# A change to a kernel

A Trainium2 kernel in Tile for eight cores. Each change is traced through the code before it is run; then its result is given, and at the end why.

## The inputs

From the reference program:

~~~python
D_MODEL = 1024
BATCH = 1
SEQ = 1024
DEPTH = 1
DEC_BATCH = 1
DEC_SEQ = 512
PAST_LEN = 128
MIX_WIDTH = D_MODEL
MLA_HEADS = 8
QK_NOPE = 64
QK_ROPE = 32
V_HEAD = 64
MLA_WIDTH = MLA_HEADS * V_HEAD
Q_LORA = 256
KV_LORA = 256
FNET_GROUPS = 4
FNET_WIDTH = MIX_WIDTH - MLA_WIDTH
FNET_GROUP_DIM = FNET_WIDTH // FNET_GROUPS
IN_COLS = Q_LORA + KV_LORA + QK_ROPE + FNET_WIDTH
D_FF = 2816
CONV_W = 3
ROPE_THETA = 10000.0
RMS_EPS = 1e-6
Q_BLOCK = 128
ATTN_SCALE = 1.0 / math.sqrt(QK_NOPE + QK_ROPE)
kernel_name = "hybrid_mla_fnet_convffn_encoder"
_drawn_inputs = setup_float32
def setup_float32(seed: int = 0) -> dict:
    key = jax.random.key(0)
    ks = jax.random.split(key, 20)
    f32 = jnp.float32
    def nrm(k, shape, fan_in):
        return jax.random.normal(k, shape, f32) * (fan_in ** -0.5)
    def gain(k, dim):
        return 1.0 + 0.02 * jax.random.normal(k, (DEPTH, dim), f32)
    return {
        "x_prompt": jax.random.normal(ks[0], (BATCH, SEQ, D_MODEL), f32),
        "x_sample": jax.random.normal(ks[1], (DEC_BATCH, DEC_SEQ, D_MODEL), f32),
        "g_pre_mix": gain(ks[2], D_MODEL),
        "w_in": nrm(ks[3], (DEPTH, D_MODEL, IN_COLS), D_MODEL),
        "g_q": gain(ks[4], Q_LORA),
        "w_uq": nrm(ks[5], (DEPTH, Q_LORA, MLA_HEADS * (QK_NOPE + QK_ROPE)), Q_LORA),
        "g_kv": gain(ks[6], KV_LORA),
        "w_ukv": nrm(ks[7], (DEPTH, KV_LORA, MLA_HEADS * (QK_NOPE + V_HEAD)), KV_LORA),
        "w_fnet": nrm(ks[8], (DEPTH, FNET_GROUPS, FNET_GROUP_DIM, FNET_GROUP_DIM), FNET_GROUP_DIM),
        "w_out": nrm(ks[9], (DEPTH, MIX_WIDTH, D_MODEL), MIX_WIDTH),
        "g_post_mix": gain(ks[10], D_MODEL),
        "g_pre_ffn": gain(ks[11], D_MODEL),
        "w_gate": nrm(ks[12], (DEPTH, D_MODEL, D_FF), D_MODEL),
        "w_up": nrm(ks[13], (DEPTH, D_MODEL, D_FF), D_MODEL),
        "conv_w": nrm(ks[14], (DEPTH, CONV_W, D_FF), CONV_W),
        "conv_b": 0.01 * jax.random.normal(ks[15], (DEPTH, D_FF), f32),
        "w_down": nrm(ks[16], (DEPTH, D_FF, D_MODEL), D_FF),
        "g_post_ffn": gain(ks[17], D_MODEL),
    }
def setup_float32(seed=0):
    import zlib
    import numpy as np
    out = dict(_drawn_inputs(seed))
    spreads = {}
    factors = {'g_pre_mix': 3.33,
     'g_q': 8.0,
     'g_kv': 8.0,
     'g_post_mix': 3.536,
     'g_pre_ffn': 3.388,
     'conv_b': 22.834,
     'g_post_ffn': 17.762}
    for name, (base, spread) in spreads.items():
        noise = np.random.default_rng([zlib.crc32(name.encode()), seed]).standard_normal(out[name].shape)
        drawn = base * np.exp(spread * noise) if base else spread * noise
        out[name] = __import__('jax').numpy.asarray(drawn.astype(out[name].dtype))
    for name, factor in factors.items():
        out[name] = (out[name] * factor).astype(out[name].dtype)
    return out
def setup_inputs():
    return {k: jnp.asarray(v).astype(jnp.bfloat16) for k, v in setup_float32(0).items()}
~~~

## The kernel

This version passes the check below.

~~~python
import math
import ml_dtypes
import numpy as np
import concourse.bass as bass
from concourse import mybir
from concourse.libnrt import PhysicalAddress, get_dma_mask_from_physical, logical_to_physical_core_id
BF = mybir.dt.bfloat16
FH = mybir.dt.float16
F32 = mybir.dt.float32
ALU = mybir.AluOpType
AF = mybir.ActivationFunctionType
AX = mybir.AxisListType
ALL = ("core_a", "core_b", "hbm")
GROUPS = [list(range(8))]
EPS = 1e-6
NF = 22
MSCALE = 256.0
def input_shard_spec():
    return {
        "x_prompt": (None, ALL, None),
        "x_sample": (None, ALL, None),
    }
def _tables():
    l = np.arange(128)
    a = 2 * np.pi * (np.outer(l, l) % 128) / 128
    sc = 1 / math.sqrt(128)
    ident = np.eye(128)
    cst = np.concatenate([ident, np.cos(a) * sc, -np.sin(a) * sc], 1).astype(np.float16)
    tp = np.zeros((8, 128, 8, 256), np.float16)
    ts = np.zeros((8, 128, 8, 128), np.float16)
    for r in range(8):
        k = np.arange(r * 128, r * 128 + 128)
        s = np.arange(1024).reshape(8, 128)
        a = 2 * np.pi * ((s[:, :, None] * k) % 1024) / 1024
        tp[r, :, :, :128] = (np.cos(a) / 32).transpose(1, 0, 2)
        tp[r, :, :, 128:] = (np.sin(a) / 32).transpose(1, 0, 2)
        k = np.arange(r * 64, r * 64 + 64)
        s = np.arange(512).reshape(8, 64)
        a = 2 * np.pi * ((s[:, :, None] * k) % 512) / 512
        for h in range(2):
            ts[r, h * 64 : h * 64 + 64, :, :64] = (np.cos(a) / math.sqrt(512)).transpose(1, 0, 2)
            ts[r, h * 64 : h * 64 + 64, :, 64:] = (np.sin(a) / math.sqrt(512)).transpose(1, 0, 2)
    tp = tp.reshape(8 * 128, 2048)
    ts = ts.reshape(8 * 128, 1024)
    pos = np.arange(1024, dtype=np.float32)
    inv = 10000.0 ** (-np.arange(0, 32, 2, dtype=np.float32) / 32)
    ang = (pos[:, None] * inv[None, :]).astype(np.float32).T
    c, s = np.cos(ang), np.sin(ang)
    rope = np.concatenate([c, c, -s, s], 0).astype(np.float16)
    rope = np.concatenate([np.concatenate([rope[:, r * 128 : r * 128 + 128], rope[:, r * 64 : r * 64 + 64]], 1) for r in range(8)], 0)
    j = np.arange(128)
    pair = (j[:, None] % 64 == j[None, :] % 64).astype(np.float32)
    return cst, tp, ts, rope, pair
def kernel(tc, ins, outs):
    nc = tc.nc
    cst, tp, ts, rope, pair = _tables()
    d_cst = nc.inline_tensor(cst, "t_cst")
    d_tp = nc.inline_tensor(tp, "t_tp")
    d_ts = nc.inline_tensor(ts, "t_ts")
    d_rope = nc.inline_tensor(rope, "t_rope")
    d_pair = nc.inline_tensor(pair, "t_pair")
    pid = nc.partition_id()
    V, S, G, T, Y = nc.vector, nc.scalar, nc.gpsimd, nc.tensor, nc.sync
    x_p, x_s = ins["x_prompt"][0], ins["x_sample"][0]
    w_in, w_out = ins["w_in"][0], ins["w_out"][0]
    SYNC = mybir.DependencyInfo(mybir.DependencyClass.Sync, mybir.DependencyReason.DATA)
    def after(a, b):
        tc.add_manual_dep(a.ins, b.ins.name, SYNC, reason="gate")
    PEE, ACE, DVE, PLE = mybir.EngineType.PE, mybir.EngineType.Activation, mybir.EngineType.DVE, mybir.EngineType.Pool
    with (
        tc.sbuf_pool(name="keep", bufs=1) as keep,
        tc.psum_pool(name="ps", bufs=1) as pp,
    ):
        def b1(name):
            return pp.tile([128, 512], F32, name=name, tag="b1", bufs=3)
        def b2(name):
            return pp.tile([128, 1024], F32, name=name, tag="b2", bufs=2)
        def bo(name):
            return pp.tile([128, 512], F32, name=name, tag="po", bufs=1)
        xr = keep.tile([128, 3, 512], BF, name="xr")
        gT = keep.tile([128, 108], F32, name="gT")
        gpm2 = keep.tile([128, 512], BF, name="gpm2")
        gpf2 = keep.tile([128, 512], BF, name="gpf2")
        cs = keep.tile([128, 384], FH, name="cs")
        pr = keep.tile([128, 128], F32, name="pr")
        eps = keep.tile([128, 1], F32, name="eps")
        ident = cs[:, 0:128]
        T9 = keep.tile([128, 9, 192], FH, name="T9")
        fT = keep.tile([128, 4, 192], FH, name="fT")
        x1 = keep.tile([128, 3, 512], F32, name="x1")
        h2 = keep.tile([128, 8, 196], FH, name="h2")
        hsend = keep.tile([128, 32], FH, name="hsend")
        hall = keep.tile([128, 10, 32], FH, name="hall")
        act = keep.tile([128, NF, 194], BF, name="act")
        wo = keep.tile([128, 8, 1024], BF, name="wo")
        wup = keep.tile([128, 8, 2816], BF, name="wup")
        scr = keep.tile([128, 1024], BF, name="scr")
        st = keep.tile([128, 32], F32, name="st")
        wz = keep.tile([128, 512], BF, name="wz")
        def rstd(dst, ssq, n, p=128):
            S.activation(dst, ssq, AF.Ln, scale=1.0 / n, bias=eps[0:p, :])
            S.activation(dst, dst, AF.Exp, scale=-0.5)
        def warm(n):
            d = bo("warm")
            for _ in range(n):
                T.matmul(d[:], wz[:, 0:128], wz[:], start=True, stop=True)
        with tc.sbuf_pool(name="early", bufs=1) as ea:
            xp = ea.tile([128, 1024], BF, name="xp")
            xs = ea.tile([64, 1024], BF, name="xs")
            win = ea.tile([128, 8, 1056], BF, name="win")
            gr = ea.tile([108, 128], BF, name="gr")
            wkr = ea.tile([128, 8, 64], BF, name="wkr")
            hT = ea.tile([128, 8, 192], FH, name="hT")
            lat = ea.tile([128, 4, 192], FH, name="lat")
            src = ea.tile([128, 8, 512], FH, name="src")
            rall = ea.tile([128, 8, 512], FH, name="rall")
            ub = ea.tile([128, 768], FH, name="ub")
            uall = ea.tile([128, 8, 768], FH, name="uall")
            tpt = ea.tile([128, 8, 256], FH, name="tpt")
            tst = ea.tile([128, 8, 128], FH, name="tst")
            rpo = ea.tile([128, 192], FH, name="rpo")
            wqn = wup[:, 0:2, 2048:2816]
            wqr = ea.tile([128, 2, 8, 64], BF, name="wqr")
            wkv = ea.tile([128, 2, 8, 128], BF, name="wkv")
            wf = ea.tile([128, 4, 128], BF, name="wf")
            M12 = ea.tile([128, 2, 512], FH, name="M12")
            qs = ea.tile([128, 512], FH, name="qs")
            ks = ea.tile([128, 512], FH, name="ks")
            va = ea.tile([128, 12, 65], FH, name="va")
            ones = ea.tile([128, 128], BF, name="ones")
            asrc = ea.tile([64, 8, 192], FH, name="asrc")
            GH = [ea.tile([128, 512], FH, name=f"GH{i}") for i in range(3)]
            sq = scr[:, 0:768].rearrange("p (a t) -> p a t", a=4)
            rsb = ea.tile([128, 2, 192], F32, name="rsb")
            xnp = ea.tile([128, 1024], FH, name="xnp")
            xns = ea.tile([64, 1024], FH, name="xns")
            idb = ea.tile([128, 128], BF, name="idb")
            gatet = ea.tile([128, 8], FH, name="gatet")
            rtk = ea.tile([128, 2, 192], FH, name="rtk")
            rtq = ea.tile([128, 8, 192], FH, name="rtq")
            w3 = w_in.rearrange("(k p) n -> p k n", p=128)
            Y.dma_start(out=xp[:], in_=x_p)
            Y.dma_start(out=xs[:], in_=x_s)
            off = 0
            offs = {}
            Y.dma_start(out=cs[:], in_=d_cst[:, :])
            for n, cnt in (("g_pre_mix", 8), ("g_q", 2), ("g_kv", 2), ("g_pre_ffn", 8), ("conv_b", 22)):
                (Y if n == "g_pre_mix" else G).dma_start(out=gr[off : off + cnt, :], in_=ins[n][0].rearrange("(r c) -> r c", c=128))
                offs[n] = off
                off += cnt
            G.dma_start(out=gr[off : off + 66, :], in_=ins["conv_w"][0].rearrange("j (r c) -> (j r) c", c=128))
            offs["conv_w"] = off
            Y.dma_start(out=win[:, :, 0:256], in_=w3[:, :, 0:256])
            Y.dma_start(out=win[:, :, 256:544], in_=w3[:, :, 256:544])
            Y.dma_start(out=rpo[64:128, :], in_=d_rope[bass.ds(pid * 64, 64), :])
            Y.dma_start(out=wqn, in_=ins["w_uq"][0].rearrange("(c p) n -> p c n", p=128))
            Y.dma_start(out=wkv[:].rearrange("p c h n -> p c (h n)"), in_=ins["w_ukv"][0].rearrange("(c p) n -> p c n", p=128))
            Y.dma_start(out=win[:, :, 544:1056], in_=w3[:, :, 544:1056])
            Y.dma_start(out=wf[:], in_=ins["w_fnet"][0].rearrange("g l d -> l g d"))
            Y.dma_start(out=tpt[:].rearrange("p r k -> p (r k)"), in_=d_tp[bass.ds(pid * 128, 128), :])
            Y.dma_start(out=wo[:, 0:4, :], in_=w_out.rearrange("(k p) n -> p k n", p=128)[:, 0:4, :])
            two = lambda t, a, b: t[a:b, :].rearrange("p (u c) -> p u c", u=2)[:, :, 0:384].rearrange("p u (h t) -> p u h t", h=2)
            uh = lambda a: a.rearrange("p (u h) t -> p u h t", u=2)
            with tc.manual_schedule(engines={PEE, ACE, DVE}):
                S.preload_act_table_set("natural_log_exp_and_others")
                V.memset(wz[:], 0.0)
                V.memset(eps[:], EPS)
                V.memset(ones[:], 1.0 / 256)
                V.memset(src[96:128, :, 0:192], 0.0)
                G.memset(src[96:128, :, 192:384], MSCALE)
                G.memset(va[:, :, 64:65], 1.0)
                G.memset(act[:, :, 128:130], 0.0)
                G.memset(hall[:], 0.0)
                warm(10)
                S.activation(scr[:], xp[:], AF.Square, accum_out=st[:, 0:1])
                rstd(st[:, 0:1], st[:, 0:1], 1024)
                V.scalar_tensor_tensor(xns[:], xs[:], 1.0, xs[:], ALU.mult, ALU.mult, accum_out=st[0:64, 1:2])
                rstd(st[0:64, 1:2], st[0:64, 1:2], 1024, 64)
                V.tensor_copy(idb[:], ident)
                gps = b1("gps")
                gpsb = gps[:].bitcast(BF)
                V.tensor_scalar(xnp[:], xp[:], st[:, 0:1], None, ALU.mult)
                V.tensor_scalar(xns[:], xs[:], st[0:64, 1:2], None, ALU.mult)
                T.transpose(gpsb[:, 0:8], gr[0:8, :], idb[0:8, 0:8])
                V.tensor_copy(gT[:, 0:8], gpsb[:, 0:8])
                for xn, P, c0 in ((xnp, 128, 0), (xns, 64, 128)):
                    tps = b1("tps")
                    tv = tps[:].bitcast(FH).rearrange("p (k t) -> p k t", k=8)[:, :, 0:P]
                    for k in range(8):
                        T.transpose(tv[:, k, :], xn[:, k * 128 : (k + 1) * 128], cs[0:P, 0:P])
                    if P == 128:
                        V.tensor_tensor(hT[:, :, 0:128], tv, gT[:, 0:8].unsqueeze(2).to_broadcast([128, 8, 128]), ALU.mult)
                    else:
                        for k in range(4):
                            S.activation(hT[:, k, 128:192], tv[:, k, :], AF.Copy, scale=gT[:, k : k + 1])
                        V.tensor_tensor(hT[:, 4:8, 128:192], tv[:, 4:8, :], gT[:, 4:8].unsqueeze(2).to_broadcast([128, 4, 64]), ALU.mult)
                warm(4)
                G.tensor_copy(wkr[:, :, 0:32], win[:, :, 512:544])
                G.tensor_copy(wkr[:, :, 32:48], win[:, :, 528:544])
                G.tensor_copy(wkr[:, :, 48:64], win[:, :, 512:528])
                wqv = wqn.rearrange("p c (h n) -> p c h n", h=8)
                for c in range(2):
                    G.tensor_copy(wqr[:, c, :, 0:32], wqv[:, c, :, 64:96])
                    G.tensor_copy(wqr[:, c, :, 32:48], wqv[:, c, :, 80:96])
                    G.tensor_copy(wqr[:, c, :, 48:64], wqv[:, c, :, 64:80])
                lps = {}
                def lat_mm(w, i):
                    if i == 0:
                        lps[w] = b1("pl")
                    for k in range(8):
                        T.matmul(lps[w][:, i * 192 : i * 192 + 192], win[:, k, (2 * w + i) * 128 : (2 * w + i) * 128 + 128],
                                 hT[:, k, :], start=k == 0, stop=k == 7)
                    if i == 1:
                        S.activation(sq[:, 2 * w : 2 * w + 2, :], lps[w][:, 0:384].rearrange("p (i t) -> p i t", i=2), AF.Square)
                def lat_norm(w):
                    ms = bo("ms")
                    for i in range(2):
                        T.matmul(ms[:, 0:192], ones[:], sq[:, 2 * w + i, :], start=i == 0, stop=i == 1)
                    rstd(rsb[:, w, :], ms[:, 0:192], 1)
                    for i in range(2):
                        V.scalar_tensor_tensor(lat[:, 2 * w + i, :], lps[w][:, i * 192 : i * 192 + 192],
                                               gT[:, 8 + 2 * w + i : 9 + 2 * w + i], rsb[:, w, :], ALU.mult, ALU.mult)
                def k_mm(hh):
                    pkk = b1("pkk")
                    for h in range(2):
                        for c in range(2):
                            T.matmul(pkk[0:64, h * 192 : h * 192 + 192], wkv[:, c, hh * 2 + h, 0:64], lat[:, 2 + c, :], start=c == 0, stop=c == 1)
                    S.activation(src[0:64, hh * 2 : hh * 2 + 2, 192:384], pkk[0:64, 0:384].rearrange("p (h t) -> p h t", h=2), AF.Copy)
                gps1 = b1("gps1")
                gps1b = gps1[:].bitcast(BF)
                T.transpose(gps1b[:, 0:12], gr[0:12, :], idb[0:12, 0:12])
                V.tensor_copy(gT[:, 8:12], gps1b[:, 8:12])
                lat_mm(0, 0)
                lat_mm(0, 1)
                lat_mm(1, 0)
                lat_norm(0)
                lat_mm(1, 1)
                pk = b1("pkr")
                for k in range(8):
                    T.matmul(pk[64:128, 0:192], wkr[:, k, :], hT[:, k, :], start=k == 0, stop=k == 7)
                V.tensor_tensor(rtk[64:128, 0, :], pk[64:128, 0:192], rpo[64:128, :], ALU.mult)
                V.tensor_tensor(rtk[64:96, 1, :], rtk[64:96, 0, :], rtk[96:128, 0, :], ALU.add)
                G.tensor_copy(src[64:96, :, 192:384], rtk[64:96, 1, :].unsqueeze(1).to_broadcast([32, 8, 192]))
                def q_mm(hh):
                    pq = b2("pq")
                    for h in range(2):
                        for c in range(2):
                            hd = hh * 2 + h
                            T.matmul(pq[0:64, h * 192 : h * 192 + 192], wqv[:, c, hd, 0:64], lat[:, c, :], start=c == 0, stop=c == 1)
                            T.matmul(pq[64:128, 512 + h * 192 : 704 + h * 192], wqr[:, c, hd, :], lat[:, c, :], start=c == 0, stop=c == 1)
                    sl = slice(hh * 2, hh * 2 + 2)
                    S.activation(src[0:64, sl, 0:192], pq[0:64, 0:384].rearrange("p (h t) -> p h t", h=2), AF.Copy)
                    V.tensor_tensor(rtq[64:128, sl, :], pq[64:128, 512:896].rearrange("p (h t) -> p h t", h=2),
                                    rpo[64:128, :].unsqueeze(1).to_broadcast([64, 2, 192]), ALU.mult)
                    if hh % 2:
                        s4 = slice(hh * 2 - 2, hh * 2 + 2)
                        V.tensor_tensor(src[64:96, s4, 0:192], rtq[64:96, s4, :], rtq[96:128, s4, :], ALU.add)
                lat_norm(1)
                q_mm(0)
                q_mm(1)
                k_mm(0)
                k_mm(1)
                q_mm(2)
                q_mm(3)
                pvp = bo("pvp")
                for c in range(2):
                    T.matmul(pvp[:].rearrange("p (h d) -> p h d", h=8), lat[:, 2 + c, 0:128], wkv[:, c, :, 64:128], start=c == 0, stop=c == 1)
                S.activation(src[:, :, 384:448], pvp[:].rearrange("p (h d) -> p h d", h=8), AF.Copy)
                k_mm(2)
                k_mm(3)
                pvs = b1("pvs")
                for c in range(2):
                    for h in range(2):
                        T.matmul(pvs[h * 64 : h * 64 + 64, :].rearrange("p (h d) -> p h d", h=8), lat[:, 2 + c, 128:192],
                                 wkv[:, c, :, 64:128], start=c == 0, stop=c == 1)
                S.activation(src[:, :, 448:512], pvs[:].rearrange("p (h d) -> p h d", h=8), AF.Copy)
                pu = b1("pu")
                pus = b1("pus")
                for k in range(8):
                    T.matmul(pu[:], hT[:, k, 0:128], win[:, k, 544:1056], start=k == 0, stop=k == 7)
                S.activation(ub[:, 0:512], pu[:], AF.Copy)
                for k in range(8):
                    for h in range(2):
                        T.matmul(pus[h * 64 : h * 64 + 64, 0:256], hT[:, k, 128:192],
                                 win[:, k, 544 + h * 256 : 800 + h * 256], start=k == 0, stop=k == 7)
                S.activation(ub[:, 512:768], pus[:, 0:256], AF.Copy)
                gps2 = b1("gps2")
                gps2b = gps2[:].bitcast(BF)
                T.transpose(gps2b[:, 0:108], gr[:], idb[0:108, 0:108])
                V.tensor_copy(gT[:, 12:108], gps2b[:, 12:108])
                warm(6)
            mx = ea.tile([128, 12], F32, name="mx")
            mh = ea.tile([128, 12], FH, name="mh")
            rc = ea.tile([128, 12], F32, name="rc")
            pTs, atk = {}, {}
            def pass1(ch, qt):
                j = ch * 4 + qt
                if ch < 2:
                    s1 = b2("s1")
                    for h in range(2):
                        T.matmul(s1[:, h * 512 : h * 512 + 512].rearrange("p (r t) -> p r t", r=4), rall[0:96, j, 0:128],
                                 rall[0:96, h * 4 : h * 4 + 4, 192:320], start=True, stop=True)
                    V.reduce_max(mx[:, j : j + 1], s1[:], AX.X)
                else:
                    s1 = b2("s1s")
                    for h in range(2):
                        T.matmul(s1[:, h * 512 : h * 512 + 512], qs[0:96, (qt + h) * 128 : (qt + h) * 128 + 128], ks[0:96, :], start=True, stop=True)
                    V.reduce_max(mx[:, j : j + 2], s1[:].rearrange("p (h k) -> p h k", h=2), AX.X)
            def m12():
                for i in range(2):
                    pm = b1("pm12")
                    T.matmul(pm[:], cs[:, 128 + i * 128 : 256 + i * 128], wf[:].rearrange("l g d -> l (g d)"), start=True, stop=True)
                    S.activation(M12[:, i, :], pm[:], AF.Copy)
            def mhs(ch):
                j = ch * 4
                V.tensor_scalar(mh[:, j : j + 4], mx[:, j : j + 4], -1.0 / MSCALE, None, ALU.mult)
            def maxrow(ch):
                j = ch * 4
                pr96 = bo("pr96")
                for qt in range(4):
                    T.matmul(pr96[96:97, qt * 128 : qt * 128 + 128], mh[:, j + qt : j + qt + 1], ident, start=True, stop=True, tile_position=(0, 96))
                if ch < 2:
                    S.activation(rall[96:97, 4 * ch : 4 * ch + 4, 0:128], pr96[96:97, :].rearrange("p (r t) -> p r t", r=4), AF.Copy)
                else:
                    S.activation(qs[96:97, :], pr96[96:97, :], AF.Copy)
            s2s = {}
            def pass2s_mm(i):
                s2s[i] = b2("s2s")
                for j in range(2):
                    kt = 2 * i + j
                    T.matmul(s2s[i][:, j * 512 : j * 512 + 512], ks[0:97, kt * 128 : kt * 128 + 128], qs[0:97, :], start=True, stop=True)
            def pass2s_exp(i):
                if i == 0:
                    pTs[2] = ea.tile([128, 8, 512], FH, name="pT", bufs=2)
                S.activation(pTs[2][:, 2 * i : 2 * i + 2, :].rearrange("p k q -> p (k q)"), s2s[i][:], AF.Exp, scale=1.0 / math.sqrt(96.0))
            def pass2(ch, kt):
                if kt == 0:
                    pTs[ch] = ea.tile([128, 8, 512], FH, name="pT", bufs=2)
                pT = pTs[ch]
                s2 = b1("s2")
                if ch < 2:
                    T.matmul(s2[:].rearrange("p (r t) -> p r t", r=4), rall[0:97, kt, 192:320], rall[0:97, 4 * ch : 4 * ch + 4, 0:128],
                             start=True, stop=True)
                else:
                    T.matmul(s2[:], ks[0:97, kt * 128 : kt * 128 + 128], qs[0:97, :], start=True, stop=True)
                S.activation(pT[:, kt, :], s2[:], AF.Exp, scale=1.0 / math.sqrt(96.0))
            def pv(ch):
                kn = 8 if ch < 2 else 4
                po = bo("po")
                for qt in range(4):
                    for kt in range(kn):
                        T.matmul(po[:, qt * 65 : qt * 65 + 65], pTs[ch][:, kt, qt * 128 : qt * 128 + 128],
                                 va[:, (8 if ch == 2 else 0) + kt, :], start=kt == 0, stop=kt == kn - 1)
                pov = po[:, 0:260].rearrange("p (q d) -> p q d", d=65)
                rcv = rc[:, ch * 4 : ch * 4 + 4].unsqueeze(2)
                V.reciprocal(rcv, pov[:, :, 64:65])
                atk[ch] = ea.tile([128, 4, 64], FH, name="atk", bufs=2)
                V.tensor_tensor(atk[ch][:], pov[:, :, 0:64], rcv.to_broadcast([128, 4, 64]), ALU.mult)
            def tr(ch):
                pt = bo("pt")
                ptv = pt[0:64, 0:256].bitcast(FH)
                for qt in range(4):
                    T.transpose(ptv[:, qt * 128 : qt * 128 + 128], atk[ch][:, qt, :], ident)
                if ch < 2:
                    V.tensor_copy(asrc[:, 4 * ch : 4 * ch + 4, 0:128], ptv.rearrange("p (r t) -> p r t", r=4))
                else:
                    V.tensor_copy(asrc[:, :, 128:192], ptv.rearrange("p (r t) -> p r t", r=8))
            pgs = {}
            def fa(part, g0, g1):
                if g0 == 0:
                    pgs[part] = b1("pg")
                for g in range(g0, g1):
                    for r in range(8):
                        T.matmul(pgs[part][:, g * 128 : g * 128 + 128].rearrange("p (a t) -> p a t", a=2), uall[:, r, g * 128 : g * 128 + 128],
                                 tpt[:, r, :].rearrange("p (a t) -> p a t", a=2)[:, :, part * 64 : part * 64 + 64], start=r == 0, stop=r == 7)
                if g1 == 4:
                    S.activation(GH[part][:], pgs[part][:], AF.Copy)
            def fas():
                pg = b2("pgs")
                for g in range(2):
                    for r in range(8):
                        for h in range(2):
                            T.matmul(pg[:, h * 512 + g * 128 : h * 512 + g * 128 + 128], uall[h * 64 : h * 64 + 64, r, 512 + g * 128 : 640 + g * 128],
                                     tst[h * 64 : h * 64 + 64, r, :], start=r == 0, stop=r == 7)
                S.activation(GH[2][:].rearrange("p (h n) -> p h n", h=2), pg[:].rearrange("p (h n) -> p h n", h=2)[:, :, 0:256], AF.Copy)
            def fb(part):
                pf = b1("pf")
                for g in range(4):
                    for i in range(2):
                        T.matmul(pf[:, g * 64 : g * 64 + 64], M12[:, i, g * 128 : g * 128 + 128], GH[part][:, g * 128 + i * 64 : g * 128 + i * 64 + 64],
                                 start=i == 0, stop=i == 1)
                V.tensor_copy(fT[:, :, part * 64 : part * 64 + 64], pf[:, 0:256].rearrange("p (g t) -> p g t", g=4))
            def a2a(c, d):
                with tc.collective(replica_groups=GROUPS, shared_outs=[T9[0:64, 1:9, c:d], T9[64:128, 0:8, c:d]], sems=1) as cc:
                    (rv,) = cc.sems
                    i1 = cc.remote_dma_broadcast_einops(T9[0:64, 1:9, c:d], asrc[:, :, c:d], remote_sem=rv, rearrange="R p S f -> S p R f")
                    i2 = cc.remote_dma_broadcast_einops(T9[64:128, 0:8, c:d], asrc[:, :, c:d], remote_sem=rv, rearrange="R p S f -> S p R f")
                    cc.wait_inc(rv, i1 + i2, acquire=[T9[:, :, c:d]])
            lh = lambda k, a, b: T9[:, 2 * k + 1, a:b] if k < 4 else fT[:, k - 4, a:b]
            A0 = (0, 64, 130)
            H0 = (1, 65, 131)
            gpre = gT[:, 12:20]
            def sq_sum(src, c, p2):
                S.activation(scr[:, 0:512], src, AF.Square, accum_out=st[:, c : c + 1])
                T.matmul(p2, pr[:], st[:, c : c + 1], start=True, stop=True)
            def scale_by(src, gain, c, xres, dst, a=0, b=512):
                tmp = ea.tile([128, 512], F32, name="tmp", bufs=2)
                V.scalar_tensor_tensor(tmp[:, a:b], src[:, a:b], st[:, c : c + 1], gain[:, a:b], ALU.mult, ALU.mult)
                V.tensor_tensor(dst[:, a:b], tmp[:, a:b], xres[:, a:b], ALU.add)
            pms, sbs, hns = {}, {}, {}
            def mix(g, k0, k1):
                if k0 == 4:
                    pms[g] = b1("pm")
                for k in range(k0, k1):
                    for h in range(2):
                        T.matmul(pms[g][h * 64 : h * 64 + 64, :], lh(k, g * 64, g * 64 + 64), wo[:, k, h * 512 : h * 512 + 512],
                                 start=k == 4, stop=k == 3)
            def sA(g):
                if g == 0:
                    sbs["a"] = b2("sba")
                sq_sum(pms[g][:], 2 + 4 * g, sbs["a"][:, g : g + 1])
            def rA(g):
                rstd(st[:, 3 + 4 * g : 4 + 4 * g], sbs["a"][:, g : g + 1], 1024)
            def resid(g):
                scale_by(pms[g][:], gpm2[:], 3 + 4 * g, xr[:, g, :], x1[:, g, :])
            def sB(g):
                sq_sum(x1[:, g, :], 4 + 4 * g, sbs["a"][:, 4 + g : 5 + g])
            def rB(g):
                rstd(st[:, 5 + 4 * g : 6 + 4 * g], sbs["a"][:, 4 + g : 5 + g], 1024)
            def hnorm(g):
                hns[g] = ea.tile([128, 512], FH, name="hn", bufs=2)
                V.tensor_scalar(hns[g][:], x1[:, g, :], st[:, 5 + 4 * g : 6 + 4 * g], None, ALU.mult)
            def trans(g):
                if g == 0:
                    sbs["t"] = b2("sbt")
                tv = sbs["t"][:].bitcast(FH)[:, g * 512 : g * 512 + 512].rearrange("p (j h t) -> p j h t", j=4, h=2)
                for j in range(4):
                    T.transpose(tv[:, j].rearrange("p h t -> p (h t)"), hns[g][:, j * 128 : j * 128 + 128], ident)
                V.tensor_tensor(h2[:, :, H0[g] : H0[g] + 64].rearrange("p (h j) t -> p j h t", h=2), tv,
                                gpre.rearrange("p (h j) -> p j h", h=2).unsqueeze(3).to_broadcast([128, 4, 2, 64]), ALU.mult)
            pus2 = {}
            def up(g, f0, f1):
                for f in range(f0, f1):
                    if f % 8 == 0:
                        pus2[g] = b1("pu2")
                    for k in range(8):
                        T.matmul(pus2[g][:, (f % 8) * 64 : (f % 8) * 64 + 64], wup[:, k, f * 128 : f * 128 + 128], h2[:, k, H0[g] : H0[g] + 64],
                                 start=k == 0, stop=k == 7)
                    if f % 8 == 7 or f == NF - 1:
                        fa = f - f % 8
                        pus2["last"] = S.activation(act[:, fa : f + 1, A0[g] : A0[g] + 64], pus2[g][:, 0 : (f + 1 - fa) * 64].rearrange("p (f t) -> p f t", t=64), AF.Copy)
            with tc.manual_schedule(engines={PEE, ACE, DVE, PLE}):
                with tc.collective(replica_groups=GROUPS, shared_outs=[rall[:], uall[:]], sems=2) as cc:
                    ra, rb = cc.sems
                    i1 = cc.remote_dma_broadcast_einops(rall[:], src[:], remote_sem=ra, rearrange="R p S f -> S p R f")
                    i2 = cc.remote_dma_broadcast_einops(uall[:], ub[:], remote_sem=rb, repeat="R p f -> S p R f")
                    cc.wait_inc(ra, i1, acquire=[rall[:]])
                    G.tensor_copy(va[:, 0:8, 0:64], rall[:, :, 384:448])
                    G.tensor_copy(ks[0:97, :].rearrange("p (r t) -> p r t", r=8), rall[0:97, :, 320:384])
                    G.tensor_copy(qs[0:96, :].rearrange("p (r t) -> p r t", r=8), rall[0:96, :, 128:192])
                    rv2 = rall[:].rearrange("p (t h) f -> p t h f", h=2)
                    for h in range(2):
                        G.tensor_copy(va[h * 64 : h * 64 + 64, 8:12, 0:64], rv2[h * 64 : h * 64 + 64, :, h, 448:512])
                    cc.wait_inc(rb, i2, acquire=[uall[:]])
                gate1 = G.tensor_copy(gatet[:, 0:1], uall[:, 7, 0:1])
                wup3 = ins["w_up"][0].rearrange("(k p) n -> p k n", p=128)
                after(Y.dma_start(out=tst[:].rearrange("p r k -> p (r k)"), in_=d_ts[bass.ds(pid * 128, 128), :]), gate1)
                after(Y.dma_start(out=wo[:, 4:8, :], in_=w_out.rearrange("(k p) n -> p k n", p=128)[:, 4:8, :]), gate1)
                gm = ins["g_post_mix"]
                gf = ins["g_post_ffn"]
                after(Y.dma_start(out=pr[:], in_=d_pair[:, :]), gate1)
                for h in range(2):
                    after(Y.dma_start(out=xr[h * 64 : h * 64 + 64, 0:2, :], in_=x_p[:, h * 512 : h * 512 + 512].rearrange("(g t) n -> t g n", t=64)), gate1)
                    after(Y.dma_start(out=xr[h * 64 : h * 64 + 64, 2, :], in_=x_s[:, h * 512 : h * 512 + 512]), gate1)
                    after(Y.dma_start(out=gpm2[h * 64 : h * 64 + 64, :], in_=gm[0:1, h * 512 : h * 512 + 512].to_broadcast([64, 512])), gate1)
                for c in range(4):
                    after(Y.dma_start(out=wup[:, :, c * 256 : c * 256 + 256], in_=wup3[:, :, c * 256 : c * 256 + 256]), gate1)
                pass1(0, 0)
                pass1(0, 1)
                warm(3)
                pass1(0, 2)
                warm(2)
                pass1(0, 3)
                m12()
                mhs(0)
                pass1(1, 0)
                maxrow(0)
                pass1(1, 1)
                pass2(0, 0)
                pass2(0, 1)
                pass1(1, 2)
                pass2(0, 2)
                pass2(0, 3)
                pass1(1, 3)
                pass2(0, 4)
                pass2(0, 5)
                mhs(1)
                pass1(2, 0)
                pass2(0, 6)
                maxrow(1)
                pass2(0, 7)
                pass2(1, 0)
                pass2(1, 1)
                pass1(2, 2)
                pv(0)
                pass2(1, 2)
                pass2(1, 3)
                pass2(1, 4)
                mhs(2)
                tr(0)
                pass2(1, 5)
                pass2(1, 6)
                pass2(1, 7)
                maxrow(2)
                fa(0, 0, 2)
                pv(1)
                fa(0, 2, 3)
                tr(1)
                a2a(0, 128)
                gate2 = G.tensor_copy(gatet[:, 1:2], T9[:, 4, 0:1])
                wups = []
                for c in range(4, 11):
                    wups.append(Y.dma_start(out=wup[:, :, c * 256 : c * 256 + 256], in_=wup3[:, :, c * 256 : c * 256 + 256]))
                    after(wups[-1], wups[-4] if len(wups) > 3 else gate2)
                for h in range(2):
                    after(Y.dma_start(out=gpf2[h * 64 : h * 64 + 64, :], in_=gf[0:1, h * 512 : h * 512 + 512].to_broadcast([64, 512])), wups[-2])
                fa(0, 3, 4)
                pass2s_mm(0)
                pass2s_exp(0)
                fb(0)
                pass2s_mm(1)
                pass2s_exp(1)
                mix(0, 4, 8)
                mix(0, 0, 4)
                pv(2)
                fa(1, 0, 1)
                sA(0)
                rA(0)
                fa(1, 1, 2)
                resid(0)
                tr(2)
                a2a(128, 192)
                fa(1, 2, 4)
                fas()
                sB(0)
                rB(0)
                fb(1)
                hnorm(0)
                mix(1, 4, 8)
                trans(0)
                fb(2)
                mix(1, 0, 4)
                up(0, 0, 3)
                sA(1)
                rA(1)
                resid(1)
                up(0, 3, 12)
                sB(1)
                rB(1)
                hnorm(1)
                mix(2, 4, 8)
                mix(2, 0, 4)
                trans(1)
                up(0, 12, 16)
                sA(2)
                rA(2)
                resid(2)
                up(0, 16, NF)
                up(1, 0, 4)
                sB(2)
                rB(2)
                hnorm(2)
                pl = S.preload_act_table_set("gelu_apprx_tanh_and_others")
                up(1, 4, 10)
                trans(2)
                up(1, 10, NF)
                up(2, 0, NF)
        with tc.sbuf_pool(name="late", bufs=1, reuse_waits="tile") as la:
            wga = la.tile([128, 8, 2816], BF, name="wga")
            wga3 = ins["w_gate"][0].rearrange("(k p) n -> p k n", p=128)
            for c in range(11):
                wups.append(Y.dma_start(out=wga[:, :, c * 256 : c * 256 + 256], in_=wga3[:, :, c * 256 : c * 256 + 256]))
                after(wups[-1], wups[-4])
            wd = la.tile([128, NF, 1024], BF, name="wd")
            wd3 = ins["w_down"][0].rearrange("(f p) n -> p f n", p=128)
            for f in range(0, NF, 2):
                wups.append(Y.dma_start(out=wd[:, f : f + 2, :], in_=wd3[:, f : f + 2, :]))
                after(wups[-1], wups[-4])
            hs = hsend[:].rearrange("p (k e) -> p k e", e=4)
            for e, c in enumerate((1, 128, 131, 194)):
                G.tensor_copy(hs[:, :, e : e + 1], h2[:, :, c : c + 1])
            with tc.collective(replica_groups=GROUPS, shared_outs=[hall[:, 1:9, :]], sems=1) as cc:
                (rv,) = cc.sems
                inc = cc.remote_dma_broadcast_einops(hall[:, 1:9, :], hsend[:], remote_sem=rv, repeat="R p f -> S p R f")
                cc.wait_inc(rv, inc, acquire=[hall[:]])
            hv = hall[:].rearrange("p r (k e) -> p r k e", e=4)
            for c, d, e in ((0, 0, 1), (129, 2, 0), (130, 0, 3), (195, 2, 2)):
                V.tensor_copy(h2[:, :, c : c + 1], hv[:, bass.ds(pid + d, 1), :, e : e + 1].rearrange("p r k e -> p (r k) e"))
            cw = lambda j, f: gT[:, offs["conv_w"] + j * 22 + f : offs["conv_w"] + j * 22 + f + 1]
            cb = lambda f: gT[:, offs["conv_b"] + f : offs["conv_b"] + f + 1]
            o0 = outs[0][0].rearrange("(r g t) n -> g t r n", g=2, t=64)
            o1 = outs[1][0].rearrange("(r t) n -> t r n", t=64)
            cvs, ges = {}, {}
            def gate_a(f):
                pg2 = (bo if f % 4 == 3 else b1)("pg2")
                for k in range(8):
                    T.matmul(pg2[:, 0:196], wga[:, k, f * 128 : f * 128 + 128], h2[:, k, :], start=k == 0, stop=k == 7)
                cv = cvs[f] = la.tile([128, 194], F32, name="cv", bufs=3)
                S.activation(cv[:], pg2[:, 1:195], AF.Identity, scale=cw(1, f), bias=cb(f))
                V.scalar_tensor_tensor(cv[:], pg2[:, 0:194], cw(0, f), cv[:], ALU.mult, ALU.add)
                V.scalar_tensor_tensor(cv[:], pg2[:, 2:196], cw(2, f), cv[:], ALU.mult, ALU.add)
            def gate_b(f):
                ge = la.tile([128, 194], BF, name="ge", bufs=3)
                S.activation(ge[:], cvs[f][:], AF.Gelu_apprx_tanh)
                G.tensor_tensor(act[:, f, :], ge[:], act[:, f, :], ALU.mult)
            with tc.manual_schedule(engines={PEE, ACE, DVE}):
                for f in range(NF):
                    gate_a(f)
                    if f:
                        gate_b(f - 1)
                gate_b(NF - 1)
                S.preload_act_table_set("natural_log_exp_and_others")
                pds = {}
                def down(g, f0, f1):
                    if f0 == 0:
                        pds[g] = b2("pd")
                    for f in range(f0, f1):
                        for h in range(2):
                            T.matmul(pds[g][h * 64 : h * 64 + 64, 0:512], act[:, f, A0[g] : A0[g] + 64], wd[:, f, h * 512 : h * 512 + 512],
                                     start=f == 0, stop=f == NF - 1)
                def finish(g):
                    pd = pds[g]
                    tmp = la.tile([128, 512], F32, name="tmp", bufs=2)
                    yb = la.tile([128, 2, 256], BF, name="yb", bufs=3)
                    c = 14 + 2 * g
                    sq_sum(pd[:, 0:512], c, pd[:, 512:513])
                    rstd(st[:, c + 1 : c + 2], pd[:, 512:513], 1024)
                    ya = wup[:].rearrange("p k n -> p (k n)")[:, g * 4096 : g * 4096 + 4096].rearrange("p (c r n) -> p c r n", r=8, c=2)
                    for i in range(2):
                        n = slice(i * 256, i * 256 + 256)
                        V.scalar_tensor_tensor(tmp[:, n], pd[:, n], st[:, c + 1 : c + 2], gpf2[:, n], ALU.mult, ALU.mult)
                        V.tensor_tensor(yb[:, i, :], tmp[:, n], x1[:, g, n], ALU.add)
                    with tc.collective(replica_groups=GROUPS, shared_outs=[ya], sems=2, stream=f"y{g}") as cc:
                        for arm in tc.SwitchCoreId([mybir.EngineType.Pool]):
                            rank = arm.logical % 8
                            base = arm.logical - rank
                            phys = [logical_to_physical_core_id(base + q, arm.node_id_4, trn_type="TRN2") for q in range(8)]
                            to = PhysicalAddress.from_phys(phys[0], node_id=arm.node_id_4)
                            masks = [get_dma_mask_from_physical(q, phys[0]) for q in phys]
                            for i in range(2):
                                cc.remote_dma(ya[:, i, rank, :], yb[:, i, :], remote_sem=cc.sems[i], pid=to.pnc, routing_id=to.rid, dma_engine_mask=masks[rank])
                            if rank == 0:
                                for i in range(2):
                                    cc.wait_inc(cc.sems[i], sum(bin(m).count("1") for m in masks), acquire=[ya[:, i]])
                    for i in range(2):
                        for h in range(2):
                            a0 = h * 512 + i * 256
                            Y.dma_start(out=(o0[g] if g < 2 else o1)[:, :, a0 : a0 + 256], in_=ya[h * 64 : h * 64 + 64, i])
                down(0, 0, NF)
                down(1, 0, 4)
                finish(0)
                down(1, 4, NF)
                down(2, 0, 4)
                finish(1)
                down(2, 4, NF)
                finish(2)
~~~

## The check

Each version is built for the chip and then run in the instruction-level simulator with its race detector on. The run must end, and the outputs must be finite and agree with the reference within bounds. A version can fail by a data race, a semaphore race, a deadlock, NaN or inf, wrong values, a read of memory that it has not written, or a refusal by the build. The simulator fills memory that was never written with NaN and refuses most reads of bytes that still belong to an earlier tile. Tile gives a tile its slot at its first write; tiles of one tag take their slots in the order in which the code first writes them, while other ready work may be reordered; a deadlock over slots is found when the kernel is built.

## Change 1, to the kernel above

~~~diff
--- before.py
+++ after.py
@@ -373,18 +373,20 @@
                     for r in range(8):
                         T.matmul(pgs[part][:, g * 128 : g * 128 + 128].rearrange("p (a t) -> p a t", a=2), uall[:, r, g * 128 : g * 128 + 128],
                                  tpt[:, r, :].rearrange("p (a t) -> p a t", a=2)[:, :, part * 64 : part * 64 + 64], start=r == 0, stop=r == 7)
-                if g1 == 4:
-                    S.activation(GH[part][:], pgs[part][:], AF.Copy)
-            def fas():
-                pg = b2("pgs")
-                for g in range(2):
-                    for r in range(8):
-                        for h in range(2):
-                            T.matmul(pg[:, h * 512 + g * 128 : h * 512 + g * 128 + 128], uall[h * 64 : h * 64 + 64, r, 512 + g * 128 : 640 + g * 128],
-                                     tst[h * 64 : h * 64 + 64, r, :], start=r == 0, stop=r == 7)
-                S.activation(GH[2][:].rearrange("p (h n) -> p h n", h=2), pg[:].rearrange("p (h n) -> p h n", h=2)[:, :, 0:256], AF.Copy)
+            def fa_out(part):
+                S.activation(GH[part][:], pgs[part][:], AF.Copy)
+            def fas(g):
+                if g == 0:
+                    pgs["s"] = b2("pgs")
+                pg = pgs["s"]
+                for r in range(8):
+                    for h in range(2):
+                        T.matmul(pg[:, h * 512 + g * 128 : h * 512 + g * 128 + 128], uall[h * 64 : h * 64 + 64, r, 512 + g * 128 : 640 + g * 128],
+                                 tst[h * 64 : h * 64 + 64, r, :], start=r == 0, stop=r == 7)
+            def fas_out():
+                S.activation(GH[2][:].rearrange("p (h n) -> p h n", h=2), pgs["s"][:].rearrange("p (h n) -> p h n", h=2)[:, :, 0:256], AF.Copy)
             def fb(part):
-                pf = b1("pf")
+                pf = (bo if part else b1)("pf")
                 for g in range(4):
                     for i in range(2):
                         T.matmul(pf[:, g * 64 : g * 64 + 64], M12[:, i, g * 128 : g * 128 + 128], GH[part][:, g * 128 + i * 64 : g * 128 + i * 64 + 64],
@@ -400,33 +402,38 @@
             A0 = (0, 64, 130)
             H0 = (1, 65, 131)
             gpre = gT[:, 12:20]
-            def sq_sum(src, c, p2):
+            def sq_sum(src, c):
                 S.activation(scr[:, 0:512], src, AF.Square, accum_out=st[:, c : c + 1])
+            def pair_sum(c, p2):
                 T.matmul(p2, pr[:], st[:, c : c + 1], start=True, stop=True)
-            def scale_by(src, gain, c, xres, dst, a=0, b=512):
-                tmp = ea.tile([128, 512], F32, name="tmp", bufs=2)
-                V.scalar_tensor_tensor(tmp[:, a:b], src[:, a:b], st[:, c : c + 1], gain[:, a:b], ALU.mult, ALU.mult)
-                V.tensor_tensor(dst[:, a:b], tmp[:, a:b], xres[:, a:b], ALU.add)
-            pms, sbs, hns = {}, {}, {}
+            pms, sbs, hns, tms = {}, {}, {}, {}
+            order = ((4, 3), (0, 7), (4, 3))
             def mix(g, k0, k1):
-                if k0 == 4:
+                if k0 == order[g][0]:
                     pms[g] = b1("pm")
                 for k in range(k0, k1):
                     for h in range(2):
                         T.matmul(pms[g][h * 64 : h * 64 + 64, :], lh(k, g * 64, g * 64 + 64), wo[:, k, h * 512 : h * 512 + 512],
-                                 start=k == 4, stop=k == 3)
+                                 start=k == order[g][0], stop=k == order[g][1])
             def sA(g):
-                if g == 0:
-                    sbs["a"] = b2("sba")
-                sq_sum(pms[g][:], 2 + 4 * g, sbs["a"][:, g : g + 1])
+                sq_sum(pms[g][:], 2 + 4 * g)
+            def pA(g):
+                sbs["a", g] = bo("sba")[:, 0:1]
+                pair_sum(2 + 4 * g, sbs["a", g])
             def rA(g):
-                rstd(st[:, 3 + 4 * g : 4 + 4 * g], sbs["a"][:, g : g + 1], 1024)
+                rstd(st[:, 3 + 4 * g : 4 + 4 * g], sbs["a", g], 1024)
+            def tA(g):
+                tms[g] = ea.tile([128, 512], F32, name="tmp", bufs=2)
+                V.tensor_tensor(tms[g][:], pms[g][:], gpm2[:], ALU.mult)
             def resid(g):
-                scale_by(pms[g][:], gpm2[:], 3 + 4 * g, xr[:, g, :], x1[:, g, :])
+                V.scalar_tensor_tensor(x1[:, g, :], tms[g][:], st[:, 3 + 4 * g : 4 + 4 * g], xr[:, g, :], ALU.mult, ALU.add)
             def sB(g):
-                sq_sum(x1[:, g, :], 4 + 4 * g, sbs["a"][:, 4 + g : 5 + g])
+                sq_sum(x1[:, g, :], 4 + 4 * g)
+            def pB(g):
+                sbs["b", g] = bo("sbb")[:, 0:1]
+                pair_sum(4 + 4 * g, sbs["b", g])
             def rB(g):
-                rstd(st[:, 5 + 4 * g : 6 + 4 * g], sbs["a"][:, 4 + g : 5 + g], 1024)
+                rstd(st[:, 5 + 4 * g : 6 + 4 * g], sbs["b", g], 1024)
             def hnorm(g):
                 hns[g] = ea.tile([128, 512], FH, name="hn", bufs=2)
                 V.tensor_scalar(hns[g][:], x1[:, g, :], st[:, 5 + 4 * g : 6 + 4 * g], None, ALU.mult)
@@ -438,7 +445,7 @@
                     T.transpose(tv[:, j].rearrange("p h t -> p (h t)"), hns[g][:, j * 128 : j * 128 + 128], ident)
                 V.tensor_tensor(h2[:, :, H0[g] : H0[g] + 64].rearrange("p (h j) t -> p j h t", h=2), tv,
                                 gpre.rearrange("p (h j) -> p j h", h=2).unsqueeze(3).to_broadcast([128, 4, 2, 64]), ALU.mult)
-            pus2 = {}
+            pus2, pue = {}, {}
             def up(g, f0, f1):
                 for f in range(f0, f1):
                     if f % 8 == 0:
@@ -446,9 +453,10 @@
                     for k in range(8):
                         T.matmul(pus2[g][:, (f % 8) * 64 : (f % 8) * 64 + 64], wup[:, k, f * 128 : f * 128 + 128], h2[:, k, H0[g] : H0[g] + 64],
                                  start=k == 0, stop=k == 7)
-                    if f % 8 == 7 or f == NF - 1:
-                        fa = f - f % 8
-                        pus2["last"] = S.activation(act[:, fa : f + 1, A0[g] : A0[g] + 64], pus2[g][:, 0 : (f + 1 - fa) * 64].rearrange("p (f t) -> p f t", t=64), AF.Copy)
+                    pue[g, f // 8] = pus2[g]
+            def upo(g, i):
+                n = min(8, NF - 8 * i)
+                S.activation(act[:, 8 * i : 8 * i + n, A0[g] : A0[g] + 64], pue[g, i][:, 0 : n * 64].rearrange("p (f t) -> p f t", t=64), AF.Copy)
             with tc.manual_schedule(engines={PEE, ACE, DVE, PLE}):
                 with tc.collective(replica_groups=GROUPS, shared_outs=[rall[:], uall[:]], sems=2) as cc:
                     ra, rb = cc.sems
@@ -525,56 +533,79 @@
                 for h in range(2):
                     after(Y.dma_start(out=gpf2[h * 64 : h * 64 + 64, :], in_=gf[0:1, h * 512 : h * 512 + 512].to_broadcast([64, 512])), wups[-2])
                 fa(0, 3, 4)
+                fa_out(0)
                 pass2s_mm(0)
                 pass2s_exp(0)
+                fa(1, 0, 1)
                 fb(0)
                 pass2s_mm(1)
                 pass2s_exp(1)
+                fa(1, 1, 2)
                 mix(0, 4, 8)
                 mix(0, 0, 4)
+                sA(0)
+                fa(1, 2, 3)
                 pv(2)
-                fa(1, 0, 1)
-                sA(0)
+                tA(0)
+                pA(0)
                 rA(0)
-                fa(1, 1, 2)
                 resid(0)
+                fa(1, 3, 4)
+                fa_out(1)
                 tr(2)
                 a2a(128, 192)
-                fa(1, 2, 4)
-                fas()
                 sB(0)
+                mix(1, 0, 4)
+                pB(0)
                 rB(0)
+                fas(0)
                 fb(1)
                 hnorm(0)
                 mix(1, 4, 8)
+                sA(1)
                 trans(0)
-                fb(2)
-                mix(1, 0, 4)
-                up(0, 0, 3)
-                sA(1)
+                tA(1)
+                fas(1)
+                fas_out()
+                pA(1)
                 rA(1)
                 resid(1)
-                up(0, 3, 12)
+                fb(2)
+                up(0, 0, 8)
                 sB(1)
+                upo(0, 0)
+                up(0, 8, 9)
+                pB(1)
                 rB(1)
                 hnorm(1)
                 mix(2, 4, 8)
                 mix(2, 0, 4)
+                sA(2)
                 trans(1)
-                up(0, 12, 16)
-                sA(2)
+                tA(2)
+                up(0, 9, 12)
+                pA(2)
                 rA(2)
                 resid(2)
+                up(0, 12, 16)
+                upo(0, 1)
+                sB(2)
                 up(0, 16, NF)
-                up(1, 0, 4)
-                sB(2)
+                pB(2)
                 rB(2)
+                upo(0, 2)
+                S.preload_act_table_set("gelu_apprx_tanh_and_others")
                 hnorm(2)
-                pl = S.preload_act_table_set("gelu_apprx_tanh_and_others")
-                up(1, 4, 10)
+                up(1, 0, 8)
+                upo(1, 0)
                 trans(2)
-                up(1, 10, NF)
-                up(2, 0, NF)
+                up(1, 8, 16)
+                upo(1, 1)
+                up(1, 16, NF)
+                upo(1, 2)
+                for i in range(3):
+                    up(2, 8 * i, min(NF, 8 * i + 8))
+                    upo(2, i)
         with tc.sbuf_pool(name="late", bufs=1, reuse_waits="tile") as la:
             wga = la.tile([128, 8, 2816], BF, name="wga")
             wga3 = ins["w_gate"][0].rearrange("(k p) n -> p k n", p=128)
@@ -633,13 +664,15 @@
                     tmp = la.tile([128, 512], F32, name="tmp", bufs=2)
                     yb = la.tile([128, 2, 256], BF, name="yb", bufs=3)
                     c = 14 + 2 * g
-                    sq_sum(pd[:, 0:512], c, pd[:, 512:513])
-                    rstd(st[:, c + 1 : c + 2], pd[:, 512:513], 1024)
+                    p2 = bo("p2")
+                    sq_sum(pd[:, 0:512], c)
+                    pair_sum(c, p2[:, 0:1])
+                    rstd(st[:, c + 1 : c + 2], p2[:, 0:1], 1024)
                     ya = wup[:].rearrange("p k n -> p (k n)")[:, g * 4096 : g * 4096 + 4096].rearrange("p (c r n) -> p c r n", r=8, c=2)
+                    V.tensor_tensor(tmp[:], pd[:, 0:512], gpf2[:], ALU.mult)
                     for i in range(2):
                         n = slice(i * 256, i * 256 + 256)
-                        V.scalar_tensor_tensor(tmp[:, n], pd[:, n], st[:, c + 1 : c + 2], gpf2[:, n], ALU.mult, ALU.mult)
-                        V.tensor_tensor(yb[:, i, :], tmp[:, n], x1[:, g, n], ALU.add)
+                        V.scalar_tensor_tensor(yb[:, i, :], tmp[:, n], st[:, c + 1 : c + 2], x1[:, g, n], ALU.mult, ALU.add)
                     with tc.collective(replica_groups=GROUPS, shared_outs=[ya], sems=2, stream=f"y{g}") as cc:
                         for arm in tc.SwitchCoreId([mybir.EngineType.Pool]):
                             rank = arm.logical % 8
~~~

### Trace

1. The hunks, in order.
- `fa` loses its copy, which becomes `fa_out`. `fas` is split into `fas(g)` and `fas_out`, with its two-bank tile kept in `pgs["s"]`. `fb` takes tag `po` for parts 1 and 2.
- `sq_sum` loses its matmul, which becomes `pair_sum`. `scale_by` becomes `tA` plus `resid`. The sums go to tag `po` (`sba`, `sbb`) instead of one long-lived b2 tile. `mix` gets `order`.
- `up` records tiles in `pue`, and `upo` copies them out to `act`.
- The call list is reordered, and the gelu preload moves ahead.
- `finish` puts its sum into `bo("p2")` and multiplies by `gpf2` before the row scale.

2. Names first. `scale_by`, `pl` and `pus2["last"]` have no remaining reader in the printed code. `sq_sum` has three kinds of caller, `sA`, `sB` and `finish`, and all now pass two arguments. `fas(g)` is called with 0 and 1, and `fas_out()` follows the second. `sbs["a", g]` and `sbs["b", g]` are set in `pA`/`pB` ahead of `rA`/`rB` in each group. Nothing is undefined.

3. Tag b1 has three slots. Could a tile wait on a release that lies behind it in the fixed order of PE, ACT and DVE? First writes in code order:
- `pg` part 0, last read by `fa_out(0)`.
- `pg` part 1 at `fa(1, 0, 1)`; `pf` part 0 at `fb(0)`. The earlier `s2` tiles have been read by their exponentials.
- `pm`0 at `mix(0, 4, 8)`: the live ones are `pg`1 and possibly `pf`0, and `pg`0 was read before. Three slots suffice.
- `pm`1 at `mix(1, 0, 4)`: by then `fa_out(1)` has read `pg`1, the copy in `fb(0)` has read `pf`0 and `tA(0)` has read `pm`0. All three reads stand earlier.

4. The b1 list continues with `pu2`(0,0) at `up(0, 0, 8)`, where only `pm`1 could be live, and `tA(1)` has already read it. `pu2`(0,1) starts at `up(0, 8, 9)`, after `upo(0, 0)`. `pm`2 starts at `mix(2, 4, 8)` while `pu2`(0,1) is open, so two are live. `up(0, 16, NF)` opens `pu2`(0,2) after `upo(0, 1)` and `tA(2)`. In groups 1 and 2 every block of eight is followed by its `upo`. No first write needs a later read.

5. Tag po has one slot, and the change loads it heavily. In code order: `po` of `pv(2)`, `sba`0, `pt` of `tr(2)`, `sbb`0, `pf`1, `sba`1, `pf`2, `sbb`1, `sba`2, `sbb`2. Last reads:
- `pv(2)` ends with the DVE multiply into `atk[2]`, before `pA(0)`.
- `sba`0 is read by `rA(0)`, before `tr(2)`.
- `pt` is copied into `asrc` inside `tr(2)`, before `pB(0)`.
- `sbb`0 is read by `rB(0)`, before `fb(1)`; `pf`1 is copied inside `fb(1)`, before `pA(1)`.
- `rA(1)` precedes `fb(2)`, whose copy precedes `pB(1)`; then `rB(1)`, `pA(2)`, `rA(2)`, `pB(2)`, `rB(2)`.
Each last read stands before the next first write. As PE, ACT and DVE all follow one code order, these waits point backwards only.

6. Tag b2 has two slots. `s2s`0 and `s2s`1 are read by `pass2s_exp`. `pgs` opens at `fas(0)`, then `sbt` at `trans(0)` while `pgs` is open. `sbt` stays until `trans(2)`. `fas_out` closes `pgs`, and no third b2 tile is asked for until `pd`. With the old `sba` gone, two live tiles are the peak. `pd`2 needs `pd`0, whose last read is the `tensor_tensor` in `finish(0)`, ahead of `down(2, 0, 4)`.

7. Accumulation groups. Does `mix` start and stop properly? Groups 0 and 2 run k = 4..7 then 0..3, start at 4 and stop at 3. Group 1 runs 0..3 then 4..7, and `order[1]` is `(0, 7)`: start at 0, stop at 7. Tile creation tests `k0 == order[g][0]`, so `mix(1, 0, 4)` creates and `mix(1, 4, 8)` continues. The halves h write partitions 0 to 63 and 64 to 127. By the Trainium skill's PSUM page the first matmul clears bits over the bank on written quadrants only, so the halves do not disturb each other. The matmuls between the two calls of group 1 (`pB(0)`, `fas(0)`, `fb(1)`) go to other tiles, hence other banks.

8. `fas` with a gap: g = 0 completes r = 0..7 in columns 0 to 127 of each bank, before `fas(1)` starts in columns 128 to 255. The start clears bits and not data, by that same page, so finished g = 0 sums survive. The two h values use different row halves of the array but different banks (`h * 512`). `fa(1, ...)` is split per g in the same way, each g a full chain of eight.

9. Producers before readers.
- `fb(0)` needs `GH[0]`: `fa_out(0)` stands above. `fb(1)` needs `fa_out(1)`: above `tr(2)`. `fb(2)` needs `fas_out()`: above `pA(1)`.
- `mix(1, 0, 4)` reads `T9` columns 64 to 127, filled by `a2a(0, 128)`. `mix(1, 4, 8)` reads `fT` 64 to 127, after `fb(1)`. `mix(2, ...)` comes after `fb(2)` and `a2a(128, 192)`.
- The second exchange writes columns 128 to 191, disjoint from what `mix(1, 0, 4)` reads; its source `asrc` is copied in `tr(2)` just before.
- `up(0, ...)` follows `trans(0)`, `up(1, ...)` follows `trans(1)`, `up(2, ...)` follows `trans(2)`.

10. `upo` indices: i = 0 and 1 give n = 8; i = 2 gives min(8, 6) = 6, so `act` 16 to 21 and 384 columns. `pue[g, f // 8]` is set for each f, and a continued block (8, then 9..11, then 12..15) keeps the tile opened at f = 8. `upo(0, 1)` follows f = 15. All 22 blocks of all three groups reach `act`.

11. SBUF rotations: `tmp` in `ea` has two buffers. `tms[2]` at `tA(2)` reuses that of `tms[0]`, read by `resid(0)` long before. `hn` third tile comes after `trans(0)`. The `st` columns 2..13 stay distinct per group and stage: 2, 3, 4, 5, then +4.

12. Operands and arithmetic. `tA` multiplies PSUM `pms` by SBUF `gpm2`, one PSUM input. `resid` takes `tms` and `xr`, both starting at partition 0, with a [128,1] scalar: (m·g)·r + x, the old value reassociated in fp32. `finish` is likewise: `tmp` = pd·gpf2 over 512 columns, then ·`st` + `x1` into `yb`. The collective still sends `yb` after both halves are written.

13. Activation tables: could `Ln`/`Exp` run after the gelu set is loaded? `rB(2)` is the last `rstd` and stands above the preload; afterwards only `AF.Copy` runs until the late gelu calls. The ScalarE page of the Trainium skill puts copy in every set. `finish` runs after the log/exp set is preloaded again.

14. In the late block, `bo` serves `pg2` at f = 3, 7, ..., 19, each read by three ops of `gate_a`. Then `p2` is opened three times and read by `rstd` each time before the next `finish`. No conflict is left open.

15. Weighing: the riskiest access is the single-slot `po` tag carrying nine new short tiles. It is closed by each `rA`/`rB` and each `fb` copy standing ahead of the next `bo` write, as in `rB(0)` before `fb(1)`. No slot cycle, missing producer, broken accumulation or illegal operand was found. The forecast is a pass, with a small remainder for builder checks that the printed lines do not show.

Verdict before the run: it passes the check (chance of passing: 90 in 100).

### Result

The version passed the check.

## Why change 1 passed

A near version deadlocked:

~~~text
concourse.bass_interp.DeadlockException: Deadlock detected!
Tile sbt_884 (needed by I-885, InstMatmult from kernel.py::445) is waiting for a slot of tag 'b2' of pool 'ps' (bufs=2); all of that tag's slots are held by pgs_858, sba_808.
If the tiles on a line above must be live at the same time, raise bufs= for their tag or give some of them another tag.
Core 0, ins I-886, InstMatmult from kernel.py::445 deadlocked waiting for instruction I-885, InstMatmult from kernel.py::445 to start in instruction I-886
Core 0, ins I-887, InstMatmult from kernel.py::445 deadlocked waiting for instruction I-886, InstMatmult from kernel.py::445 to start in instruction I-887
[cut]
~~~

From that version to this one:

~~~diff
--- before.py
+++ after.py
@@ -419,9 +419,8 @@
                 sq_sum(pms[g][:], 2 + 4 * g)
             def pA(g):
-                if g == 0:
-                    sbs["a"] = b2("sba")
-                pair_sum(2 + 4 * g, sbs["a"][:, g : g + 1])
+                sbs["a", g] = bo("sba")[:, 0:1]
+                pair_sum(2 + 4 * g, sbs["a", g])
             def rA(g):
-                rstd(st[:, 3 + 4 * g : 4 + 4 * g], sbs["a"][:, g : g + 1], 1024)
+                rstd(st[:, 3 + 4 * g : 4 + 4 * g], sbs["a", g], 1024)
             def tA(g):
                 tms[g] = ea.tile([128, 512], F32, name="tmp", bufs=2)
@@ -432,7 +431,8 @@
                 sq_sum(x1[:, g, :], 4 + 4 * g)
             def pB(g):
-                pair_sum(4 + 4 * g, sbs["a"][:, 4 + g : 5 + g])
+                sbs["b", g] = bo("sbb")[:, 0:1]
+                pair_sum(4 + 4 * g, sbs["b", g])
             def rB(g):
-                rstd(st[:, 5 + 4 * g : 6 + 4 * g], sbs["a"][:, 4 + g : 5 + g], 1024)
+                rstd(st[:, 5 + 4 * g : 6 + 4 * g], sbs["b", g], 1024)
             def hnorm(g):
                 hns[g] = ea.tile([128, 512], FH, name="hn", bufs=2)
@@ -559,7 +559,7 @@
                 pB(0)
                 rB(0)
+                fas(0)
                 fb(1)
                 hnorm(0)
-                fas(0)
                 mix(1, 4, 8)
                 sA(1)
~~~

The change could most easily have broken in the two PSUM slots of tag `b2`. `fas(g)` now holds `pgs["s"]` from `fas(0)` until `fas_out()`, and `trans(0)`, which stands between them, opens `sbt`. That is two tiles, exactly `bufs=2`.

The near version kept a third tile alive there. Its `pA` did `sbs["a"] = b2("sba")` at g = 0, and `pB` and `rB` up to group 2 still used that tile. Its message says so: `sbt_884` waits for tag `b2`, whose slots "are held by pgs_858, sba_808". `pgs` is released only after the ScalarE copy in `fas_out()`, which needs the matmuls of `fas(1)`; the printed order puts those behind `trans(0)` on the fixed PE queue, so the transpose waits for matmuls queued behind it.

In the passing version `sbs["a", g] = bo("sba")[:, 0:1]` and `sbs["b", g] = bo("sbb")[:, 0:1]` move the sums to the single `po` slot. Each is read by `rA(g)` or `rB(g)` before the next `bo` tile is first written: `rB(0)` before `fb(1)`, `rA(1)` before `fb(2)`. The move of `fas(0)` ahead of `fb(1)` still leaves it before `trans(0)`, so by the slot count that move alone would not have helped (not run). The rule comes from the message: tiles of one tag live together need as many `bufs`.

On a chip. No chip run of this version is shown, and a pass in the simulator leaves that open.

The trace in hindsight. The forecast was right. Step 6 decided it, with step 5 for the slot that took over the sums: "With the old `sba` gone, two live tiles are the peak" is what the near version's message confirms. Step 15 is false in "carrying nine new short tiles": step 5's own list has ten tiles, of which `po` and `pt` already used the tag, so eight are new there (`sba` three times, `sbb` three times, `pf` twice); the three `p2` tiles of `finish` make eleven in all. Step 15 also calls `po` the riskiest place, while the near version's failure was in `b2`, which step 6 had counted. Step 13 is false in "afterwards only `AF.Copy` runs until the late gelu calls": `gate_a` also runs `AF.Identity` before the first gelu, which does no harm, since the ScalarE page it cites lists identity beside copy as present in every set. The pass settles the slot order at the build, and the split accumulation groups in the simulator only.

To carry over. When a change stretches a PSUM tile's life across other work, as splitting `fas` does here, count the live tiles of its tag at every first write in between against `bufs`, and check that each release stands earlier in the fixed engine order.
